# A change to a kernel

A Trainium2 kernel in raw Bass. Each change is traced through the code before it is run; then its result is given, and at the end why.

## The inputs

From the reference program:

~~~python
D_MODEL = 1024
BATCH = 1
SEQ = 256
DEPTH = 4
CHUNK = 64
N_MIXERS = 3
ALPHA = (2.0 * DEPTH) ** 0.25
BETA = (8.0 * DEPTH) ** -0.25
LN_EPS = 1e-5
RMS_EPS = 1e-5
N_SSD_LAYERS = (DEPTH + 2) // 3
N_SWA_LAYERS = (DEPTH + 1) // 3
N_CA_LAYERS = DEPTH // 3
SSD_D_INNER = 2 * D_MODEL
SSD_HEAD_DIM = 64
SSD_N_HEADS = SSD_D_INNER // SSD_HEAD_DIM
SSD_N_GROUPS = 4
SSD_HEADS_PER_GROUP = SSD_N_HEADS // SSD_N_GROUPS
SSD_D_STATE = 128
SSD_CONV = 4
SSD_CONV_DIM = SSD_D_INNER + 2 * SSD_N_GROUPS * SSD_D_STATE
SSD_IN_DIM = SSD_D_INNER + SSD_CONV_DIM + SSD_N_HEADS
SWA_N_HEADS = 16
SWA_N_KV_HEADS = 4
SWA_HEAD_DIM = D_MODEL // SWA_N_HEADS
SWA_GROUP = SWA_N_HEADS // SWA_N_KV_HEADS
SWA_WINDOW = 128
SWA_BAND_CHUNKS = SWA_WINDOW // CHUNK
SWA_IN_DIM = (SWA_N_HEADS + 2 * SWA_N_KV_HEADS) * SWA_HEAD_DIM
CA_N_HEADS = 16
CA_HEAD_DIM = D_MODEL // CA_N_HEADS
CA_PREV_CHUNKS = 8
CA_BAND = (CA_PREV_CHUNKS + 1) * CHUNK
CA_REL_CLIP = 128
MOE_N_EXPERTS = 16
~~~

The reference program's inputs, by name, type and shape:

~~~text
x: float32 [1, 256, 1024]
ssd_w_in: float32 [2, 1024, 5152]
ssd_conv_w: float32 [2, 4, 3072]
ssd_conv_b: float32 [2, 3072]
ssd_dt_bias: float32 [2, 32]
ssd_a_log: float32 [2, 32]
ssd_d_skip: float32 [2, 32]
ssd_norm_w: float32 [2, 2048]
ssd_w_out: float32 [2, 2048, 1024]
swa_w_in: float32 [1, 1024, 1536]
swa_sinks: float32 [1, 16]
swa_w_out: float32 [1, 1024, 1024]
ca_w_in: float32 [1, 1024, 3072]
ca_rel_bias: float32 [1, 16, 192]
ca_w_out: float32 [1, 1024, 1024]
router_w: float32 [1024, 16]
router_bias: float32 [16]
moe_w_gate: float32 [4, 16, 1024, 256]
moe_w_up: float32 [4, 16, 1024, 256]
moe_w_down: float32 [4, 16, 256, 1024]
ln_mix_g: float32 [4, 1024]
ln_mix_b: float32 [4, 1024]
ln_ffn_g: float32 [4, 1024]
ln_ffn_b: float32 [4, 1024]
~~~

## The kernel

This version passes the check below. Parts that the changes do not touch are left out, as marked.

~~~python
from contextlib import ExitStack
import concourse.bass as bass
from concourse import mybir
F32 = mybir.dt.float32
BF16 = mybir.dt.bfloat16
F32R = mybir.dt.float32r
I32 = mybir.dt.int32
ALU = mybir.AluOpType
ACT = mybir.ActivationFunctionType
AX = mybir.AxisListType
P = 128
D = 1024
T = 256
TT = T // P
KT = D // P
DEPTH = 4
CH = 64
ALPHA = (2.0 * DEPTH) ** 0.25
EPS = 1e-5
DI = 2 * D
NH = 32
NG = 4
HPG = NH // NG
XBC = DI + 2 * NG * 128
CT_X = DI // P
CT_BC = XBC // P
CONV = 4
AH = 16
DH = 64
KVH = 4
REL_CLIP = 128
N_REL = CH - 1 + REL_CLIP + 1
NEG = -1.0e30
NE = 16
FF = D // 4
FT = FF // P
UW = 2048
RING = 6
UPE = 3
BODY = 4
SLOT_BANKS = (2, 3, 1)
PEEL = 2
CAP = CH
PAIR = 2
E0 = 2
FILLS = 4 * NE // PAIR
SC = P + T
SSD, SWA, CA = 0, 1, 2
KINDS = [i % 3 for i in range(DEPTH)]
N_IN = {SSD: (DI + XBC) // 256, SWA: 6, CA: 12}
N_OUT = {SSD: 8, SWA: 4, CA: 4}
UNIT0 = []
PROJ0 = []
_u = _p = 0
for _k in KINDS:
    UNIT0.append(_u)
    PROJ0.append(_p)
    _u += N_IN[_k] + N_OUT[_k]
    _p += N_IN[_k]
N_UNITS = _u
def trunk(nc, a, out):
    ctx = ExitStack()
    with ctx:
        def sb(name, shape, dt=F32):
            return ctx.enter_context(nc.sbuf_tensor(name, shape, dt))
        def sem(name):
            return ctx.enter_context(nc.semaphore(name))
# ... lines 68 to 80 left out
        w_rt = sb("w_rt", [P, KT, NE])
        rt_bias = sb("rt_bias", [P, NE])
        sinks = sb("sinks", [P, AH])
        st = sb("st", [P, TT, 2, 6])
        mv = sb("mv", [P, TT, 2])
        rs = sb("rs", [P, TT])
        iota_c = sb("iota_c", [P, 2 * CAP])
        ident_r = sb("ident_r", [P, P], F32R)
        pick = sb("pick", [2 * NH, NH], F32R)
        ones_r = sb("ones_r", [P, P], F32R)
        triu_r = sb("triu_r", [P, P], F32R)
        zero = sb("zero", [1, 512], F32R)
        nwin = sb("nwin", [1, 1], I32)
        mix_ctx = ExitStack()
        xT = mix_ctx.enter_context(nc.sbuf_tensor("xT", [P, KT, T], F32))
        arena = mix_ctx.enter_context(nc.sbuf_tensor("arena", [P, 24000], F32))
        acT = mix_ctx.enter_context(nc.sbuf_tensor("acT", [2 * NH, SC], F32R))
        mix_ctx.close()
        moe_ctx = ExitStack()
        def mb(name, shape, dt=F32):
            return moe_ctx.enter_context(nc.sbuf_tensor(name, shape, dt))
        slot_tok = mb("slot_tok", [P, NE, T], BF16)
        x_hi = mb("x_hi", [P, TT, D], F32R)
        x_lo = mb("x_lo", [P, TT, D], F32R)
        w_hi = [mb(f"{n}_hi", [P, UW], F32R) for n in ("gate", "up")]
        w_lo = [mb(f"{n}_lo", [P, UW], F32R) for n in ("gate", "up")]
        w_hi.append(mb("down_hi", [P, UW], F32R))
        w_lo.append(mb("down_lo", [P, UW], F32R))
        xg = mb("xg", [P, 2, KT, PAIR, 2 * CAP], F32R)
        disp = mb("disp", [P, TT, NE, 2 * CAP], F32R)
        gates = mb("gates", [P, TT, NE, 2], F32R)
# ... lines 112 to 114 left out
        gu = mb("gu", [CAP, 512])
        sil = mb("sil", [CAP, FF])
        hbuf = mb("hbuf", [CAP, FF])
        gate_slot = mb("gate_slot", [P, NE])
        posm = mb("posm", [P, TT, NE])
        chosen = mb("chosen", [P, TT, NE], F32R)
        rt = mb("rt", [P, 20, TT, NE])
        y_hi = mb("y_hi", [P, 2, D], F32R)
        y_lo = mb("y_lo", [P, 2, D], F32R)
        moe_ctx.close()
        top = [0]
        def take(n, reset=None):
            if reset is not None:
                top[0] = reset
            top[0] += n
            assert top[0] <= 24000
            return arena[:, top[0] - n:top[0]]
        xbc = take(8 * 259, 0).rearrange("p (c t) -> p c t", t=259)
        cacc = take(4 * T).rearrange("p (c t) -> p c t", t=T)
        cv = take(CT_BC * T).rearrange("p (c t) -> p c t", t=T)
        sz = take(CT_X * T).rearrange("p (c t) -> p c t", t=T)
        xdt = take(TT * DI).rearrange("p (a c) -> p a c", a=TT)
        cbm = take(NG * SC).rearrange("p (g c) -> p g c", g=NG)
        seg = take(2 * SC).rearrange("p (g c) -> p g c", g=2)
        dec = take(2 * SC).rearrange("p (g c) -> p g c", g=2)
        mm_ = take(2 * SC).rearrange("p (g c) -> p g c", g=2)
        dts = take(8 * TT * NH).rearrange("p (n c) -> p n c", n=8)
        par_rows = xdt[:, 0, 0:4 * P].rearrange("p (j n c) -> p j n c", j=2, n=2)
        gsum = take(NG * T, 0).rearrange("p (g t) -> p g t", g=NG)
        ytmp = take(2 * T).rearrange("p (g t) -> p g t", g=2)
        sq = take(4 * T).rearrange("p (g t) -> p g t", g=4)
        assert top[0] <= 8 * 259 + 4 * T
        qT = take(8 * T, 0).rearrange("p (c t) -> p c t", t=T)
        kT = take(8 * T).rearrange("p (c t) -> p c t", t=T)
        v = take(TT * D).rearrange("p (a c) -> p a c", a=TT)
        oT = take(8 * T).rearrange("p (c t) -> p c t", t=T)
        bias = take(2 * SC).rearrange("p (g c) -> p g c", g=2)
        lg = take(2 * SC).rearrange("p (g c) -> p g c", g=2)
        pT = take(2 * SC).rearrange("p (g c) -> p g c", g=2)
        hst = take(2 * 16).rearrange("p (g c) -> p g c", g=2)
        revx = take(384)
        rel = take(N_REL)
        ps = [ctx.enter_context(nc.psum_tensor(f"ps{i}", [P, 512], F32)) for i in range(8)]
        rev_dram = nc.dram_tensor("rev_dram", (AH, CH, 384), F32, kind="Internal").ap()
        loaded = [sem(f"loaded{s}") for s in range(RING)]
        loaded_moe = [sem(f"loaded_moe{s}") for s in range(RING)]
        S = {n: sem(n) for n in (
# ... lines 162 to 166 left out
            "dt_ps", "dt_abs", "dt_exp", "dt_u", "dt_ln", "dt_sb", "cum_ps", "cum_sb", "conv_acc", "conv_done",
            "cb_ps", "cb_sb", "xs_ps", "xdt_sb", "bc_ps", "seg_sb", "dec_sb", "m_sb", "y_ps", "y2_sb", "sq_sb",
            "ss_ps", "ss_sb", "ss_root", "yn_sb",
            "bias_sb", "rel_in", "rev_sb", "rev_out", "bias_in0", "bias_in1", "s_ps", "max_sb", "exp_sb", "p_sb", "pt_ps", "pt_sb", "o_ps", "o_sb",
            "rt_ps", "rt_exp", "gates_sb", "store", "pool_step")}
        def par_cw(j, tile, k):
            return par[:, j, k * CT_BC + tile:k * CT_BC + tile + 1]
        def par_d(j, t):
            return par[:, j, 96 + t:97 + t]
        def par_cb(j, tile):
            return par[:, j, 96 + 32 + tile:97 + 32 + tile]
        def par_nw(j, t):
            return par[:, j, 96 + 64 + t:97 + 64 + t]
# ... lines 180 to 182 left out
        def used(u):
            L = max(n for n in range(DEPTH) if UNIT0[n] <= u)
            n = u - UNIT0[L]
            if n < N_IN[KINDS[L]]:
                return S["proj_ready"], PROJ0[L] + n + 1
            n -= N_IN[KINDS[L]]
            return S["out_used"], sum(N_OUT[k] for k in KINDS[:L]) + n + 1
        def slot(u):
            L = max(n for n in range(DEPTH) if UNIT0[n] <= u)
            return (u - UNIT0[L]) % RING
        def landed(u):
            return sum(slot(n) == slot(u) for n in range(u + 1))
        def landed_moe(gw, o, e, n):
            return (gw * NE + o) * (16 * UPE // RING) + 16 * ((e * UPE + n) // RING + 1)
        def down_half(t, half):
            return t.rearrange("p (f n) -> p f n", f=FT)[:, :, half * 512:half * 512 + 512]
# ... lines 199 to 201 left out
        def _(sp):
            def put(u, src, g):
                L = max(n for n in range(DEPTH) if UNIT0[n] <= u)
                n = u - UNIT0[L]
                if n >= RING:
                    sp.wait_ge(*used(u - RING))
                elif L > 0:
                    name, per = lo_sems[n % UPE]
                    sp.wait_ge(S[name], (g * NE + (E0 - 1 + n // UPE)) * per)
                dst = ring[:, slot(u), :].rearrange("p (a b) -> p a b", a=src.shape[1])
                if u == 1:
                    sp.wait_ge(S["x_in"], 16)
                sp.dma_start(dst, src).then_inc(loaded[slot(u)], 16)
            def relative_bias():
                sp.wait_ge(S["rev_out"], 16)
                sp.wait_ge(S["bias_sb"], 8)
                for h in range(AH):
                    if h >= 2:
                        sp.wait_ge(S["max_sb"], AH + h - 1)
                    b = h % 2
                    for q0, width, col in ((0, CH, 0), (CH, P, 0), (P, 3 * CH, P), (3 * CH, T, P)):
                        src = bass.AP(rev_dram.tensor, h * CH * 384 + 255 - q0, [[383, CH], [1, width]])
                        sp.dma_start(bias[q0 % P:q0 % P + CH, b, col:col + width], src).then_inc(S[f"bias_in{b}"], 16)
            def w_in_unit(w, c):
                return w.rearrange("(p k) n -> p k n", k=KT)[:, :, c:c + 256]
            def w_out_unit(w, n):
                return w[256 * n:256 * n + 256, :].rearrange("(r p) n -> p r n", r=2)
# ... lines 229 to 256 left out
                def expert(gw, o, e, n):
                    k = e * UPE + n
                    if k < RING:
                        sp.wait_ge(*used(max(u for u in range(last - RING, last) if slot(u) == k)))
                    name, per = lo_sems[n]
                    sp.wait_ge(S[name], (gw * NE + o + (E0 + e - RING // UPE + 1)) * per)
                    dst = ring[:, k % RING, :]
                    if n == 2:
                        dst = dst.rearrange("p (r n) -> p r n", r=FT)
                    sp.dma_start(dst, views[n][o + e]).then_inc(loaded_moe[k % RING], 16)
                def step(gw, o, e):
                    if e < NE:
                        expert(gw, o, e, 0)
                    if e >= 1:
                        expert(gw, o, e - 1, 2)
                    if e < NE:
                        expert(gw, o, e, 1)
                def experts(gw):
                    for e in range(PEEL):
                        step(gw, 0, e)
                    with sp.Fori(0, (NE - 2 * PEEL) // BODY) as i:
                        o = i * BODY
                        for e in range(PEEL, PEEL + BODY):
                            step(gw, o, e)
                    for e in range(NE - PEEL, NE + 1):
                        step(gw, 0, e)
# ... lines 283 to 293 left out
        def _(pe):
            def unit_wait(u):
                pe.wait_ge(loaded[slot(u)], 16 * landed(u))
            def unit(u, r):
                return ring[:, slot(u), :].rearrange("p (a b) -> p a b", a=r)
            def turn_x(n):
                if n == 0:
                    pe.wait_ge(S["x_in"], 16)
                    pe.wait_ge(S["consts"], 7)
                else:
                    pe.wait_ge(S["ln_done"], TT * n)
                for kp in range(4):
                    for k in (2 * kp, 2 * kp + 1):
                        for tt in range(TT):
                            c = (k % 2) * T + tt * P
                            t = pe.transpose(ps[kp][:, c:c + P], x[:, tt, k:D:KT], ident[:])
                    t.then_inc(S["xt_ps"], 1)
            def project_in(u, pg):
                unit_wait(u)
                if pg >= 4:
                    pe.wait_ge(S["proj_free"], pg - 3)
                w = unit(u, KT)
                for c in range(2):
                    for k in range(KT):
                        t = pe.matmul(ps[pg % 4][:, c * T:c * T + T], w[:, k, c * P:c * P + P], xT[:, k, :],
                                      start=k == 0, stop=k == KT - 1)
                return t
# ... lines 321 to 334 left out
            def parameters():
                pe.wait_ge(S["par_in"], 16 * 8)
                pe.wait_ge(S["par_rows_d"], 2)
                for j in range(2):
                    pe.transpose(ps[7][:, 176 * j:176 * j + 96], par_rows[0:96, j, 0, :], ident[0:96, 0:96])
                    t = pe.transpose(ps[7][:, 176 * j + 96:176 * j + 176], par_rows[0:80, j, 1, :], ident[0:80, 0:80])
                t.then_inc(S["par_ps"], 1)
                pe.wait_ge(S["a_exp"], 1)
                pe.matmul(ps[6][:, 0:2 * NH], ones[0:1, :], a_row[0:1, :, :].rearrange("p a b -> p (a b)"),
                          start=True, stop=True).then_inc(S["a_ps"], 1)
            def xt_wait(n):
                pe.wait_ge(S["xt_sb"], 4 * (n + 1))
            def ssd(L):
# ... lines 348 to 359 left out
                for n in range(4):
                    project_in(u0 + n, pg0 + n).then_inc(S["proj_ready"], 1)
                    if L == 0 and n == 0:
                        parameters()
                pe.wait_ge(S["dt_sb"], 2 * (j + 1))
                da = dts[:, 1, :].rearrange("p (a h) -> p a h", a=TT)
                pe.matmul(ps[5][:, 0:NH], triu[:, 0:P], da[:, 0, :], start=True, stop=True)
                pe.matmul(ps[5][:, NH:2 * NH], ones[:, :], da[:, 0, :], start=True, stop=False)
                pe.matmul(ps[5][:, NH:2 * NH], triu[:, 0:P], da[:, 1, :], start=False, stop=True)
                pe.matmul(ps[6][0:NH, 0:T], da[:, 0, :], triu[:, :], start=True, stop=False)
                pe.matmul(ps[6][0:NH, P:T], da[:, 1, :], triu[:, 0:P], start=False, stop=True)\
                    .then_inc(S["cum_ps"], 1)
                for n in range(4, 12):
# ... lines 373 to 375 left out
                for g in range(NG):
                    bt, c_t = cv[:, CT_X + g, :], cv[:, CT_X + NG + g, :]
                    pe.matmul(ps[4 + g][:, 0:T], bt[:, 0:P], c_t[:, :], start=True, stop=True)
                    pe.matmul(ps[4 + g][:, T:SC], bt[:, P:T], c_t[:, P:T], start=True, stop=True)\
                        .then_inc(S["cb_ps"], 1)
                for n in range(12, 20):
# ... lines 382 to 392 left out
                def bc(h):
                    if h == 0:
                        pe.wait_ge(S["proj_free"], pg0 + 20)
                    if h >= 3:
                        pe.wait_ge(S["seg_sb"], 2 * (j * NH + h - 2))
                    pe.matmul(ps[h % 3][:, 0:SC], pick[:, h:h + 1].to_broadcast([2 * NH, P]), acT[:, :],
                              start=True, stop=True).then_inc(S["bc_ps"], 1)
                def yh(h):
                    b = 4 + (h // 4) % 4
                    if h == 0:
                        pe.wait_ge(S["xdt_sb"], 8 * (j + 1))
                    if h % 4 == 0 and h >= 16:
                        pe.wait_ge(S["y2_sb"], j * CT_X + 2 * (h // 4 - 3))
                    pe.wait_ge(S["m_sb"], j * NH + h + 1)
                    lo = DH * (h % 2)
                    c = T * ((h % 4) // 2)
                    o = ps[b][lo:lo + DH, :]
                    pe.matmul(o[:, c:c + T], xdt[:, 0, h * DH:h * DH + DH], mm_[:, h % 2, 0:T], start=True, stop=False)
                    t = pe.matmul(o[:, c + P:c + T], xdt[:, 1, h * DH:h * DH + DH], mm_[:, h % 2, T:SC],
                                  start=False, stop=True)
                    t.then_inc(S["y_ps"], 1)
                def sumsq(g):
                    if g >= 1:
                        pe.wait_ge(S["ss_sb"], j * NG + g)
                    for c in range(4):
                        pe.wait_ge(S["sq_sb"], j * CT_X + 4 * g + c + 1)
                        t = pe.matmul(ps[3][:, (g % 2) * T:(g % 2) * T + T], ones[:, :], sq[:, c, :],
                                      start=c == 0, stop=c == 3)
                    t.then_inc(S["ss_ps"], 1)
                bc(0)
                bc(1)
                for h in range(NH):
                    if h + 2 < NH:
                        bc(h + 2)
                    yh(h)
                    if h % 8 == 3 and h >= 8:
                        sumsq(h // 8 - 1)
                def ready(ct):
                    if ct == 0:
                        pe.wait_ge(S["y2_sb"], CT_X * (j + 1))
                    if ct == 1:
                        sumsq(NG - 1)
                    pe.wait_ge(S["yn_sb"], j * CT_X + ct + 1)
                project_out(L, sz, CT_X, ready)
            def attention(L):
                m = att[L]
                kind = KINDS[L]
                pg0, u0 = PROJ0[L], UNIT0[L]
                xt_wait(2 * L)
                nqk = 5 if kind == SWA else 8
                for n in range(nqk):
# ... lines 444 to 455 left out
                def heads(h):
                    kvh = h // (AH // KVH) if kind == SWA else h
                    lo = DH * (h % 2)
                    kc = kvh if kind == SWA else h // 2
                    return lo, kvh, kc
                def scores(h):
                    lo, kvh, kc = heads(h)
                    b = h % 2
                    if h >= 2:
                        pe.wait_ge(S["max_sb"], AH * m + h - 1)
                    q = qT[lo:lo + DH, h // 2, :]
                    k = kT[lo:lo + DH, kc, :]
                    pe.matmul(ps[b][:, 0:P], q[:, 0:P], k[:, 0:P], start=True, stop=True)
                    pe.matmul(ps[b][:, P:SC], q[:, P:T], k[:, :], start=True, stop=True).then_inc(S["s_ps"], 1)
                def turn_p(h):
                    b = 2 + h % 2
                    pe.wait_ge(S["p_sb"], AH * m + h + 1)
                    if h >= 2:
                        pe.wait_ge(S["pt_sb"], AH * m + h - 1)
                    pe.transpose(ps[b][:, 0:P], lg[:, h % 2, 0:P], ident[:])
                    pe.transpose(ps[b][:, P:2 * P], lg[:, h % 2, P:2 * P], ident[:])
                    pe.transpose(ps[b][:, 2 * P:SC], lg[:, h % 2, 2 * P:SC], ident[:]).then_inc(S["pt_ps"], 1)
                def pv(h):
                    lo, kvh, kc = heads(h)
                    b = 4 + (h // 4) % 4
                    pe.wait_ge(S["pt_sb"], AH * m + h + 1)
                    c = T * ((h % 4) // 2)
                    o = ps[b][lo:lo + DH, :]
                    pe.matmul(o[:, c:c + T], v[:, 0, kvh * DH:kvh * DH + DH], pT[:, h % 2, 0:T], start=True, stop=False)
                    pe.matmul(o[:, c + P:c + T], v[:, 1, kvh * DH:kvh * DH + DH], pT[:, h % 2, T:SC],
                              start=False, stop=True).then_inc(S["o_ps"], 1)
                scores(0)
                scores(1)
# ... lines 489 to 495 left out
            def moe(L, g):
# ... lines 497 to 517 left out
                def gather(bank, kp, pair):
                    for k in (2 * kp, 2 * kp + 1):
                        o = ps[bank][:, (k % 2) * T:(k % 2) * T + T].rearrange("p (e m c) -> p e m c", e=PAIR, m=2)
                        for part, src in enumerate((x_hi, x_lo)):
                            for tt in range(TT):
                                t = pe.matmul(o[:, :, part, :], src[:, tt, k:D:KT], disp[:, tt, pair, 0:CAP],
                                              start=tt == 0, stop=tt == TT - 1)
                    t.then_inc(S["fill_ps"], 1)
                def gate_up(gw, o, e):
                    E = gw * NE + o + (E0 + e)
# ... lines 528 to 543 left out
                def turn_h(gw, o, e):
                    pe.wait_ge(S["consts"], 7)
                    pe.wait_ge(S["h_sb"], gw * NE + o + (E0 + e))
                    for f in range(FT):
                        t = pe.transpose(ps[0][:, f * CAP:f * CAP + CAP], hbuf[:, f * P:f * P + P], ident[0:CAP, 0:CAP])
                    t.then_inc(S["ht_ps"], 1)
                def down(gw, o, e):
                    E = gw * NE + o + (E0 + e)
# ... lines 552 to 562 left out
                def combine(gw, o, e):
                    E = gw * NE + o + (E0 + e)
                    pe.wait_ge(S["sel_tok"], E + 1)
                    for half in range(2):
                        pe.wait_ge(S["ylo_sb"], 2 * E + half + 1)
                        for tt in range(TT):
                            for y in (y_hi, y_lo):
                                t = pe.matmul(ps[4 + 2 * tt + half][:, :], sel[:, e % 2, tt * P:tt * P + P],
                                              y[:, e % 2, half * 512:half * 512 + 512], start=False, stop=False,
                                              skip_group_check=True)
                    t.then_inc(S["comb_ps"], 1)
# ... lines 574 to 639 left out
        def _(act):
            steps = [0]
            def link(ins):
                steps[0] += 1
                ins.then_inc(S["act_step"], 1)
                act.wait_ge(S["act_step"], steps[0])
# ... lines 646 to 655 left out
            def xt_evac(n):
                for kp in range(4):
                    act.wait_ge(S["xt_ps"], 4 * n + kp + 1)
                    act.activation(xT[:, 2 * kp:2 * kp + 2, :], ps[kp][:, :].rearrange("p (a t) -> p a t", a=2), ACT.Copy)\
                        .then_inc(S["xt_sb"], 1)
            def norm(n):
                for tt in range(TT):
                    act.wait_ge(S["ln_stats"], TT * n + tt + 1)
                    act.activation(rs[:, tt:tt + 1], mv[:, tt, 1:2], ACT.Sqrt).then_inc(S["ln_root"], 1)
            def ssd(L):
                j = occ[L]
                pg0 = PROJ0[L]
                def silu_conv(n):
                    t0 = 2 * order[n][1]
                    act.wait_ge(S["conv_acc"], j * 12 + n + 1)
                    for c in range(2):
                        act.activation(cv[:, t0 + c, :], cacc[:, 2 * (n % 2) + c, :], ACT.Silu, bias=par_cb(j, t0 + c))\
                            .then_inc(S["conv_done"], 1)
                def softplus_exp():
                    act.wait_ge(S["dt_abs"], 2 * j + 2)
                    act.activation(dts[:, 2, :], dts[:, 3, :], ACT.Exp).then_inc(S["dt_exp"], 1)
                def softplus_ln():
                    act.wait_ge(S["dt_u"], j + 1)
                    act.activation(dts[:, 5, :], dts[:, 4, :], ACT.Ln).then_inc(S["dt_ln"], 1)
# ... lines 680 to 683 left out
                    if n >= 4:
                        act.wait_ge(S["conv_acc"], j * 12 + n - 3)
                    s = 2 * (n % 4)
                    act.activation(xbc[:, s:s + 2, 3:259], ps[(pg0 + n) % 4][:, :].rearrange("p (a t) -> p a t", a=2),
                                   ACT.Copy).then_inc(S["proj_free"], 1)
                    if n >= 1:
                        silu_conv(n - 1)
                silu_conv(11)
                for n in range(12, 20):
                    act.wait_ge(S["proj_ready"], pg0 + n + 1)
                    t0 = 2 * order[n][1]
                    act.activation(sz[:, t0:t0 + 2, :], ps[(pg0 + n) % 4][:, :].rearrange("p (a t) -> p a t", a=2),
                                   ACT.Silu).then_inc(S["proj_free"], 1)
                for h in range(NH):
                    act.wait_ge(S["seg_sb"], 2 * (j * NH + h + 1))
                    if h >= 2:
                        act.wait_ge(S["m_sb"], j * NH + h - 1)
                    act.activation(dec[:, h % 2, :], seg[:, h % 2, :], ACT.Exp).then_inc(S["dec_sb"], 1)
                    if h % 4 == 1 and h >= 4:
                        square(j, h // 4 - 1)
                for g in range(NG - 1):
                    root(j, g)
                square(j, 7)
                root(j, NG - 1)
            def root(j, g):
                act.wait_ge(S["ss_sb"], NG * j + g + 1)
                act.activation(gsum[:, g, :], gsum[:, g, :], ACT.Sqrt).then_inc(S["ss_root"], 1)
            def square(j, q):
                for c in (2 * q, 2 * q + 1):
                    act.wait_ge(S["y2_sb"], j * CT_X + c + 1)
                    if c >= 4:
                        act.wait_ge(S["ss_ps"], j * NG + c // 4)
                    act.activation(sq[:, c % 4, :], sz[:, c, :], ACT.Square).then_inc(S["sq_sb"], 1)
            def attention(L):
                m = att[L]
                kind = KINDS[L]
                pg0 = PROJ0[L]
                scale = float(DH) ** -0.5
                for n in range(4):
                    act.wait_ge(S["proj_ready"], pg0 + n + 1)
                    act.activation(qT[:, 2 * n:2 * n + 2, :], ps[(pg0 + n) % 4][:, :].rearrange("p (a t) -> p a t", a=2),
                                   ACT.Copy, scale=scale).then_inc(S["proj_free"], 1)
                if kind == SWA:
                    act.wait_ge(S["proj_ready"], pg0 + 5)
                    bank = ps[(pg0 + 4) % 4]
                    for g in range(KVH):
                        src = bank[DH * (g % 2):DH * (g % 2) + DH, (g // 2) * T:(g // 2) * T + T]
                        for half in range(2):
                            ins = act.activation(kT[DH * half:DH * half + DH, g, :], src, ACT.Copy)
                            if g == KVH - 1 and half == 1:
                                ins.then_inc(S["proj_free"], 1)
                    nv = 5
# ... lines 736 to 747 left out
                for h in range(AH):
# ... lines 749 to 757 left out
                    if h >= 2:
                        act.wait_ge(S["o_ps"], AH * m + h - 1)
                    act.activation(pT[:, b, :], ps[2 + b][:, 0:SC], ACT.Copy).then_inc(S["pt_sb"], 1)
                    if h % 4 == 3:
                        act.wait_ge(S["o_ps"], AH * m + h + 1)
# ... lines 763 to 765 left out
            def gate_high(gw, o, e):
                act.wait_ge(loaded_moe[e * UPE % RING], landed_moe(gw, o, e, 0))
                for s in range(2):
                    c = slice(s * UW // 2, (s + 1) * UW // 2)
                    act.wait_ge(S["gate_used"], (gw * NE + o) * 2 + (2 * (E0 + e) + s - 1))
                    act.activation(w_hi[0][:, c], ring[:, e * UPE % RING, c], ACT.Copy).then_inc(S["gate_hi"], 1)
            def down_high(gw, o, e, half):
                act.wait_ge(loaded_moe[(e * UPE + 2) % RING], landed_moe(gw, o, e, 2))
                act.wait_ge(S["yp_ps"], (gw * NE + o) * 2 + (2 * (E0 + e) + half - 1))
                act.activation(down_half(w_hi[2][:, :], half), down_half(ring[:, (e * UPE + 2) % RING, :], half), ACT.Copy)\
                    .then_inc(S["down_hi"], 1)
            def moe(L, g):
# ... lines 778 to 783 left out
                def fill_evac(gw, o, n, buf, kp, bank):
                    act.wait_ge(S["fill_ps"], gw * FILLS + o * 2 + (n + 1))
                    act.activation(xg[:, buf, 2 * kp:2 * kp + 2, :, :].rearrange("p k e c -> p (k e c)"),
                                   ps[bank][:, :], ACT.Copy).then_inc(S["fill_sb"], 1)
                def step(gw, o, e):
                    E = gw * NE + o + (E0 + e)
# ... lines 790 to 842 left out
            act.wait_ge(S["par_in"], 16 * 8)
            act.activation(a_row[0:1, :, :], a_row[0:1, :, :], ACT.Exp).then_inc(S["a_exp"], 1)
            g = 0
            for L in range(DEPTH):
# ... lines 847 to 858 left out
        def _(dve):
            steps = [0]
            def link(ins):
                steps[0] += 1
                ins.then_inc(S["dve_step"], 1)
                dve.wait_ge(S["dve_step"], steps[0])
# ... lines 865 to 872 left out
            for j in range(2):
                dve.tensor_copy(par_rows[0:CT_X, j, 1, :].rearrange("c (r q) -> c r q", r=2),
                                d_rows[:, j, :].unsqueeze(2).to_broadcast([CT_X, 2, DH])).then_inc(S["par_rows_d"], 1)
            dve.wait_ge(S["par_ps"], 1)
            dve.tensor_copy(par[:, :, :].rearrange("p j c -> p (j c)"), ps[7][:, 0:2 * 176]).then_inc(S["par_sb"], 1)
            dve.wait_ge(S["a_ps"], 1)
            dve.tensor_copy(a_bc[:, :, :].rearrange("p a b -> p (a b)"), ps[6][:, 0:2 * NH]).then_inc(S["a_sb"], 1)
            def norm(n):
                if n == 0:
                    dve.wait_ge(S["x_in"], 16)
                for tt in range(TT):
                    for half in range(2):
                        c = slice(half * 512, half * 512 + 512)
                        dve.scalar_tensor_tensor(x[:, tt, c], x[:, tt, c], ALPHA, ps[4 + 2 * tt + half][:, :],
                                                 ALU.mult, ALU.add).then_inc(S["res_done"], 1)
                for tt in range(TT):
                    for half in range(2):
# ... lines 890 to 896 left out
                for tt in range(TT):
# ... lines 898 to 902 left out
                    dve.scalar_tensor_tensor(x[:, tt, :], x[:, tt, :], rs[:, tt:tt + 1], ln_gb[:, 1, :],
                                             ALU.mult, ALU.add).then_inc(S["ln_done"], 1)
            def ssd(L):
                j = occ[L]
# ... lines 907 to 910 left out
                dve.wait_ge(S["dt_abs"], 2 * j + 1)
                dve.scalar_tensor_tensor(dts[:, 3, :], dts[:, 6, :], -2.0, pre, ALU.mult, ALU.add).then_inc(S["dt_abs"], 1)
                dve.wait_ge(S["dt_exp"], j + 1)
                dve.tensor_scalar(dts[:, 4, :], dts[:, 2, :], 1.0, None, ALU.add).then_inc(S["dt_u"], 1)
# ... lines 915 to 947 left out
                dve.tensor_copy(dts[:, 7, :], ps[5][:, 0:TT * NH]).then_inc(S["cum_sb"], 1)
                for lo_c, hi_c, src in ((0, T, 0), (T, SC, P)):
                    dve.tensor_copy(acT[0:NH, lo_c:hi_c], ps[6][0:NH, src:T])
                    link(dve.tensor_copy(acT[NH:2 * NH, lo_c:hi_c], ps[6][0:NH, src:T]))
                for lo_c, hi_c, src in ((0, T, 0), (T, SC, P)):
                    ins = dve.tensor_tensor(acT[NH:2 * NH, lo_c:hi_c], ps[6][0:NH, src:T], acT[NH:2 * NH, lo_c:hi_c].bitcast(F32),
                                            ALU.subtract)
# ... lines 955 to 957 left out
                for g in range(NG):
                    dve.wait_ge(S["cb_ps"], NG * j + g + 1)
                    dve.tensor_tensor(cbm[:, g, 0:T], ps[4 + g][:, 0:T], triu[:, :], ALU.mult)
                    dve.tensor_tensor(cbm[:, g, T:SC], ps[4 + g][:, T:SC], triu[:, 0:P], ALU.mult).then_inc(S["cb_sb"], 1)
                dt_v = dts[:, 0, :].rearrange("p (a h) -> p a h", a=TT)
                for q in range(8):
                    tt, c4 = q % 2, q // 2
                    dve.wait_ge(S["xs_ps"], 8 * j + q + 1)
                    dve.tensor_tensor(xdt[:, tt, 512 * c4:512 * c4 + 512].rearrange("p (h c) -> p h c", c=DH),
                                      ps[4 + q % 4][:, :].rearrange("p (h c) -> p h c", c=DH),
                                      dt_v[:, tt, 8 * c4:8 * c4 + 8].unsqueeze(2).to_broadcast([P, 8, DH]), ALU.mult)\
                        .then_inc(S["xdt_sb"], 1)
                def gating(c):
                    dve.wait_ge(S["y_ps"], j * NH + 4 * (c // 2) + 4)
                    link(dve.scalar_tensor_tensor(ytmp[:, c % 2, :], cv[:, c, :], par_d(j, c),
                                                  ps[4 + (c // 2) % 4][:, (c % 2) * T:(c % 2) * T + T], ALU.mult, ALU.add))
                    dve.tensor_tensor(sz[:, c, :], ytmp[:, c % 2, :], sz[:, c, :], ALU.mult).then_inc(S["y2_sb"], 1)
                def mean_square(g):
                    dve.wait_ge(S["ss_ps"], NG * j + g + 1)
                    dve.tensor_scalar(gsum[:, g, :], ps[3][:, (g % 2) * T:(g % 2) * T + T], 1.0 / (DI // NG), EPS,
                                      ALU.mult, ALU.add).then_inc(S["ss_sb"], 1)
                def group_norm(g):
                    dve.wait_ge(S["ss_root"], NG * j + g + 1)
                    link(dve.reciprocal(gsum[:, g, :], gsum[:, g, :]))
                    for c in range(4 * g, 4 * g + 4):
                        dve.scalar_tensor_tensor(sz[:, c, :], sz[:, c, :], par_nw(j, c), gsum[:, g, :],
                                                 ALU.mult, ALU.mult).then_inc(S["yn_sb"], 1)
                acs = dts[:, 7, :].rearrange("p (a h) -> p a h", a=TT)
                dve.wait_ge(S["cum_sb"], 2 * (j + 1))
                for h in range(NH):
                    dve.wait_ge(S["bc_ps"], j * NH + h + 1)
                    if h >= 2:
                        dve.wait_ge(S["dec_sb"], j * NH + h - 1)
                    dve.tensor_scalar(seg[:, h % 2, 0:T], ps[h % 3][:, 0:T], acs[:, 0, h:h + 1], 0.0,
                                      ALU.subtract, ALU.min).then_inc(S["seg_sb"], 1)
                    dve.tensor_scalar(seg[:, h % 2, T:SC], ps[h % 3][:, T:SC], acs[:, 1, h:h + 1], 0.0,
                                      ALU.subtract, ALU.min).then_inc(S["seg_sb"], 1)
                    if h % 4 == 1 and h >= 4:
                        gating(2 * (h // 4) - 2)
                        gating(2 * (h // 4) - 1)
                    if h in (15, 23, 31):
                        mean_square(h // 8 - 1)
                gating(14)
                gating(15)
                group_norm(0)
                mean_square(NG - 1)
                for g in range(1, NG):
                    group_norm(g)
            def attention(L):
                m = att[L]
                kind = KINDS[L]
# ... lines 1009 to 1014 left out
                for h in range(AH):
# ... lines 1016 to 1021 left out
                    else:
                        dve.wait_ge(S[f"bias_in{b}"], 16 * 4 * (h // 2 + 1))
                        bsrc, mul = bias[:, b, :], 1.0
                    if kind == CA and h == 0:
                        dve.wait_ge(S["bias_sb"], 8)
                    if h >= 2:
                        dve.wait_ge(S["pt_ps"], AH * m + h - 1)
                    link(dve.scalar_tensor_tensor(lg[:, b, :], bsrc, mul, ps[b][:, 0:SC], ALU.mult, ALU.add))
                    dve.tensor_reduce(hst[:, b, 6:7], lg[:, b, 0:P], AX.X, ALU.max)
                    link(dve.tensor_reduce(hst[:, b, 7:8], lg[:, b, P:SC], AX.X, ALU.max))
                    if kind == SWA:
                        dve.tensor_scalar(hst[:, b, 0:2], hst[:, b, 6:8], sinks[:, h:h + 1], -1.0, ALU.max, ALU.mult)\
                            .then_inc(S["max_sb"], 1)
                    else:
                        dve.tensor_scalar(hst[:, b, 0:2], hst[:, b, 6:8], -1.0, None, ALU.mult).then_inc(S["max_sb"], 1)
                    dve.wait_ge(S["exp_sb"], AH * m + h + 1)
                    if kind == SWA:
# ... lines 1039 to 1043 left out
            def low(gw, o, e, n):
                for s in range(2):
                    c = slice(s * UW // 2, (s + 1) * UW // 2)
                    dve.wait_ge(S[("gate_hi", "up_hi")[n]], (gw * NE + o) * 2 + (2 * (E0 + e) + s + 1))
                    dve.tensor_tensor(w_lo[n][:, c], ring[:, (e * UPE + n) % RING, c], w_hi[n][:, c].bitcast(F32),
                                      ALU.subtract).then_inc(S[("gate_lo", "up_lo")[n]], 1)
            def up_high(gw, o, e):
                dve.wait_ge(loaded_moe[(e * UPE + 1) % RING], landed_moe(gw, o, e, 1))
                for s in range(2):
                    c = slice(s * UW // 2, (s + 1) * UW // 2)
                    dve.wait_ge(S["up_used"], (gw * NE + o) * 2 + (2 * (E0 + e) + s - 1))
                    dve.tensor_copy(w_hi[1][:, c], ring[:, (e * UPE + 1) % RING, c]).then_inc(S["up_hi"], 1)
            def moe(L, g):
                R = lambda n: rt[:, n, :, :]
# ... lines 1058 to 1075 left out
                def one_hot(dst, src, w, tmp, c):
                    rk = rank[:, NE - w:NE].unsqueeze(1).to_broadcast([P, TT, w])
                    link(dve.tensor_reduce(m1[:, c:c + TT], src, AX.X, ALU.max))
                    link(dve.tensor_tensor(dst, src, m1[:, c:c + TT].unsqueeze(2).to_broadcast([P, TT, w]), ALU.is_equal))
                    link(dve.tensor_tensor(tmp, dst, rk, ALU.mult))
                    link(dve.tensor_reduce(m1[:, c + TT:c + 2 * TT], tmp, AX.X, ALU.max))
                    link(dve.tensor_tensor(dst, tmp, m1[:, c + TT:c + 2 * TT].unsqueeze(2).to_broadcast([P, TT, w]), ALU.is_equal))
# ... lines 1083 to 1112 left out
                def y_low(gw, o, e, half):
                    E = gw * NE + o + (E0 + e)
                    c = slice(half * 512, half * 512 + 512)
                    dve.wait_ge(S["yhi_sb"], 2 * E + half + 1)
                    dve.tensor_tensor(y_lo[:, e % 2, c], ps[1 + half][:, :], y_hi[:, e % 2, c].bitcast(F32), ALU.subtract)\
                        .then_inc(S["ylo_sb"], 1)
                def step(gw, o, e):
                    E = gw * NE + o + (E0 + e)
# ... lines 1121 to 1136 left out
                    if e < NE:
                        dve.wait_ge(S["sil_sb"], E + 1)
                        dve.scalar_tensor_tensor(hbuf[:, :], sil[:, :], gate_slot[0:CAP, bass.ds(o + e, 1)],
                                                 gu[:, FF:2 * FF], ALU.mult, ALU.mult).then_inc(S["h_sb"], 1)
                    if e >= 1:
                        y_low(gw, o, e - 1, 1)
# ... lines 1143 to 1150 left out
                def one_hot_slots(experts):
                    n = experts.stop - experts.start
                    dve.tensor_tensor(disp[:, :, experts, :],
                                      posm[:, :, experts].unsqueeze(3).to_broadcast([P, TT, n, 2 * CAP]),
                                      iota_c[:, :].unsqueeze(1).unsqueeze(1).to_broadcast([P, TT, n, 2 * CAP]), ALU.is_equal)\
                        .then_inc(S["disp_sb"], 1)
# ... lines 1157 to 1191 left out
        def _(pool):
# ... lines 1193 to 1203 left out
            pool.affine_select(out=triu[:, :], in_=triu[:, :], compare_op=ALU.is_ge, fill=0.0, base=0,
                               pattern=[[1, T]], channel_multiplier=-1).then_inc(S["consts"], 1)
            pool.iota(iota_c[:, :], pattern=[[0, 2], [1, CAP]], base=0, channel_multiplier=0, allow_small_or_imprecise_dtypes=True).then_inc(S["consts"], 1)
            pool.iota(rank[:, :], pattern=[[-1, NE]], base=NE, channel_multiplier=0, allow_small_or_imprecise_dtypes=True).then_inc(S["consts"], 1)
            def gains(n):
                if n > 0:
                    pool.wait_ge(S["ln_done"], TT * n)
                g, b = ("ln_mix_g", "ln_mix_b") if n % 2 == 0 else ("ln_ffn_g", "ln_ffn_b")
                for i, w in enumerate((g, b)):
                    pool.dma_start(ln_gb[:, i, :], a[w][n // 2:n // 2 + 1, :].to_broadcast([P, D])).then_inc(S["lngb_in"], 16)
            def ssd(L):
                j = occ[L]
                for h in range(NH):
                    pool.wait_ge(S["dec_sb"], j * NH + h + 1)
                    pool.wait_ge(S["cb_sb"], NG * (j + 1))
                    if h >= 2:
                        pool.wait_ge(S["y_ps"], j * NH + h - 1)
                    pool.tensor_tensor(mm_[:, h % 2, :], dec[:, h % 2, :], cbm[:, h // HPG, :], ALU.mult)\
                        .then_inc(S["m_sb"], 1)
            def mask(rows, b, cols, at):
                pool.memset(bias[rows, b, cols], NEG).then_inc(S["bias_sb"], 1)
                pool.wait_ge(S["bias_sb"], at)
            def swa():
                pool.wait_ge(S["ln_done"], TT * 2)
                pool.iota(lg[:, 0, 0:P], pattern=[[-1, P]], base=0, channel_multiplier=1, allow_small_or_imprecise_dtypes=True)
                pool.iota(lg[:, 0, P:SC], pattern=[[-1, T]], base=P, channel_multiplier=1, allow_small_or_imprecise_dtypes=True).then_inc(S["pool_step"], 1)
                pool.wait_ge(S["pool_step"], 2)
                pool.tensor_scalar(lg[:, 1, :], lg[:, 0, :], 0.0, -2.0, ALU.max, ALU.mult).then_inc(S["pool_step"], 1)
                pool.wait_ge(S["pool_step"], 3)
                pool.tensor_tensor(bias[:, 0, :], lg[:, 0, :], lg[:, 1, :], ALU.add).then_inc(S["pool_step"], 1)
                pool.wait_ge(S["pool_step"], 4)
                mask(slice(0, CH), 0, slice(CH, P), 1)
                mask(slice(0, CH), 0, slice(P + 3 * CH, SC), 2)
                mask(slice(0, P), 0, slice(P, P + CH), 3)
                mask(slice(CH, P), 0, slice(P + CH, P + 2 * CH), 4)
            def ca():
                pool.wait_ge(S["ln_done"], TT * 4)
                pool.dma_start(rel[0:AH, :], a["ca_rel_bias"][0]).then_inc(S["rel_in"], 16)
                for b in range(2):
                    mask(slice(0, CH), b, slice(CH, P), 5 + 2 * b)
                    mask(slice(0, CH), b, slice(P + 3 * CH, SC), 6 + 2 * b)
                pool.wait_ge(S["rev_sb"], 1)
                pool.dma_start(rev_dram, revx[0:AH, :].unsqueeze(1).to_broadcast([AH, CH, 384])).then_inc(S["rev_out"], 16)
            def moe(L, g):
                pool.wait_ge(S["nwin_sb"], L + 1)
                g1 = pool.snap(g + pool.value_load(nwin[0:1, 0:1], min_val=1, max_val=T // CAP))
                with pool.Fori(g, g1) as gw:
                    with pool.Fori(0, NE // BODY) as i:
                        for b in range(BODY):
                            for half in range(2):
                                pool.wait_ge(S["down_hi"], (gw * NE + i * BODY) * 2 + (2 * (E0 + b) + half + 1))
                                w, hi, lo = (down_half(t, half)
                                             for t in (ring[:, (b * UPE + 2) % RING, :], w_hi[2][:, :], w_lo[2][:, :]))
                                pool.tensor_tensor(lo, w, hi.bitcast(F32), ALU.subtract).then_inc(S["down_lo"], 1)
                return g1
# ... lines 1259 to 1272 left out
_INS = ["x", "ssd_w_in", "ssd_conv_w", "ssd_conv_b", "ssd_dt_bias", "ssd_a_log", "ssd_d_skip", "ssd_norm_w", "ssd_w_out",
        "swa_w_in", "swa_sinks", "swa_w_out", "ca_w_in", "ca_rel_bias", "ca_w_out", "router_w", "router_bias",
        "moe_w_gate", "moe_w_up", "moe_w_down", "ln_mix_g", "ln_mix_b", "ln_ffn_g", "ln_ffn_b"]
def kernel(**inputs):
# ... lines 1277 to 1282 left out
    for name in _INS:
        arr = _np.ascontiguousarray(inputs[name])
        arrays[f"in_{name}"] = arr
        aps[name] = nc.dram_tensor(f"in_{name}", arr.shape, _mybir.dt.from_np(arr.dtype), kind="ExternalInput").ap()
    out = nc.dram_tensor("out", (T, D), _mybir.dt.float32, kind="ExternalOutput").ap()
# ... lines 1288 to 1291 left out
~~~

## The check

Each version is built for the chip and then run in the instruction-level simulator with its race detector on. The run must end, and the outputs must be finite and agree with the reference within bounds. A version can fail by a data race, a semaphore race, a deadlock, NaN or inf, wrong values, a read of memory that it has not written, or a refusal by the build. The simulator fills memory that was never written with NaN and refuses most reads of bytes that still belong to an earlier tile. The race detector takes semaphore waits and drains, with what follows from them, as order. Queue order serves between TensorE's matmuls and transposes, except in the row-tile case below; on another engine it does not order a compute instruction's write after an earlier compute instruction's read, whatever the distance. It also counts as data races, when nothing orders them, two engines on one PSUM bank and 32-partition quadrant, reads included; two matmuls from different row tiles of one tiling mode into one bank and quadrant; and two Pool instructions in which different Q7 cores both read or both write the same 16 partitions, the cores being counted from each operand's start partition. A wait on an engine's compute instruction covers its earlier compute instructions. Most reads of SBUF or PSUM bytes last written under another tensor's name are refused, padding included.

## Change 1, to the kernel above

~~~diff
--- before.py
+++ after.py
@@ -19,6 +19,7 @@
 EPS = 1e-5
 DI = 2 * D
 NH = 32
+HB = 4
 NG = 4
 HPG = NH // NG
 XBC = DI + 2 * NG * 128
@@ -44,6 +45,7 @@
 PAIR = 2
 E0 = 2
 FILLS = 4 * NE // PAIR
+ARENA = 26400
 SC = P + T
 SSD, SWA, CA = 0, 1, 2
 KINDS = [i % 3 for i in range(DEPTH)]
@@ -93,7 +95,7 @@
         nwin = sb("nwin", [1, 1], I32)
         mix_ctx = ExitStack()
         xT = mix_ctx.enter_context(nc.sbuf_tensor("xT", [P, KT, T], F32))
-        arena = mix_ctx.enter_context(nc.sbuf_tensor("arena", [P, 24000], F32))
+        arena = mix_ctx.enter_context(nc.sbuf_tensor("arena", [P, ARENA], F32))
         acT = mix_ctx.enter_context(nc.sbuf_tensor("acT", [2 * NH, SC], F32R))
         mix_ctx.close()
         moe_ctx = ExitStack()
@@ -127,7 +129,7 @@
             if reset is not None:
                 top[0] = reset
             top[0] += n
-            assert top[0] <= 24000
+            assert top[0] <= ARENA
             return arena[:, top[0] - n:top[0]]
         xbc = take(8 * 259, 0).rearrange("p (c t) -> p c t", t=259)
         cacc = take(4 * T).rearrange("p (c t) -> p c t", t=T)
@@ -135,9 +137,9 @@
         sz = take(CT_X * T).rearrange("p (c t) -> p c t", t=T)
         xdt = take(TT * DI).rearrange("p (a c) -> p a c", a=TT)
         cbm = take(NG * SC).rearrange("p (g c) -> p g c", g=NG)
-        seg = take(2 * SC).rearrange("p (g c) -> p g c", g=2)
-        dec = take(2 * SC).rearrange("p (g c) -> p g c", g=2)
-        mm_ = take(2 * SC).rearrange("p (g c) -> p g c", g=2)
+        seg = take(HB * SC).rearrange("p (g c) -> p g c", g=HB)
+        dec = take(HB * SC).rearrange("p (g c) -> p g c", g=HB)
+        mm_ = take(HB * SC).rearrange("p (g c) -> p g c", g=HB)
         dts = take(8 * TT * NH).rearrange("p (n c) -> p n c", n=8)
         par_rows = xdt[:, 0, 0:4 * P].rearrange("p (j n c) -> p j n c", j=2, n=2)
         gsum = take(NG * T, 0).rearrange("p (g t) -> p g t", g=NG)
@@ -407,8 +409,8 @@
                     lo = DH * (h % 2)
                     c = T * ((h % 4) // 2)
                     o = ps[b][lo:lo + DH, :]
-                    pe.matmul(o[:, c:c + T], xdt[:, 0, h * DH:h * DH + DH], mm_[:, h % 2, 0:T], start=True, stop=False)
-                    t = pe.matmul(o[:, c + P:c + T], xdt[:, 1, h * DH:h * DH + DH], mm_[:, h % 2, T:SC],
+                    pe.matmul(o[:, c:c + T], xdt[:, 0, h * DH:h * DH + DH], mm_[:, h % HB, 0:T], start=True, stop=False)
+                    t = pe.matmul(o[:, c + P:c + T], xdt[:, 1, h * DH:h * DH + DH], mm_[:, h % HB, T:SC],
                                   start=False, stop=True)
                     t.then_inc(S["y_ps"], 1)
                 def sumsq(g):
@@ -425,7 +427,7 @@
                     if h + 2 < NH:
                         bc(h + 2)
                     yh(h)
-                    if h % 8 == 3 and h >= 8:
+                    if h % 8 == 4 and h >= 8:
                         sumsq(h // 8 - 1)
                 def ready(ct):
                     if ct == 0:
@@ -696,9 +698,9 @@
                                    ACT.Silu).then_inc(S["proj_free"], 1)
                 for h in range(NH):
                     act.wait_ge(S["seg_sb"], 2 * (j * NH + h + 1))
-                    if h >= 2:
-                        act.wait_ge(S["m_sb"], j * NH + h - 1)
-                    act.activation(dec[:, h % 2, :], seg[:, h % 2, :], ACT.Exp).then_inc(S["dec_sb"], 1)
+                    if h >= HB:
+                        act.wait_ge(S["m_sb"], j * NH + h - HB + 1)
+                    act.activation(dec[:, h % HB, :], seg[:, h % HB, :], ACT.Exp).then_inc(S["dec_sb"], 1)
                     if h % 4 == 1 and h >= 4:
                         square(j, h // 4 - 1)
                 for g in range(NG - 1):
@@ -986,11 +988,11 @@
                 dve.wait_ge(S["cum_sb"], 2 * (j + 1))
                 for h in range(NH):
                     dve.wait_ge(S["bc_ps"], j * NH + h + 1)
-                    if h >= 2:
-                        dve.wait_ge(S["dec_sb"], j * NH + h - 1)
-                    dve.tensor_scalar(seg[:, h % 2, 0:T], ps[h % 3][:, 0:T], acs[:, 0, h:h + 1], 0.0,
+                    if h >= HB:
+                        dve.wait_ge(S["dec_sb"], j * NH + h - HB + 1)
+                    dve.tensor_scalar(seg[:, h % HB, 0:T], ps[h % 3][:, 0:T], acs[:, 0, h:h + 1], 0.0,
                                       ALU.subtract, ALU.min).then_inc(S["seg_sb"], 1)
-                    dve.tensor_scalar(seg[:, h % 2, T:SC], ps[h % 3][:, T:SC], acs[:, 1, h:h + 1], 0.0,
+                    dve.tensor_scalar(seg[:, h % HB, T:SC], ps[h % 3][:, T:SC], acs[:, 1, h:h + 1], 0.0,
                                       ALU.subtract, ALU.min).then_inc(S["seg_sb"], 1)
                     if h % 4 == 1 and h >= 4:
                         gating(2 * (h // 4) - 2)
@@ -1216,9 +1218,9 @@
                 for h in range(NH):
                     pool.wait_ge(S["dec_sb"], j * NH + h + 1)
                     pool.wait_ge(S["cb_sb"], NG * (j + 1))
-                    if h >= 2:
-                        pool.wait_ge(S["y_ps"], j * NH + h - 1)
-                    pool.tensor_tensor(mm_[:, h % 2, :], dec[:, h % 2, :], cbm[:, h // HPG, :], ALU.mult)\
+                    if h >= HB:
+                        pool.wait_ge(S["y_ps"], j * NH + h - HB + 1)
+                    pool.tensor_tensor(mm_[:, h % HB, :], dec[:, h % HB, :], cbm[:, h // HPG, :], ALU.mult)\
                         .then_inc(S["m_sb"], 1)
             def mask(rows, b, cols, at):
                 pool.memset(bias[rows, b, cols], NEG).then_inc(S["bias_sb"], 1)
~~~

### Trace

1. Hunks in order.
 - `HB = 4` and `ARENA = 26400` are new constants. `arena` and the assert in `take` use the second.
 - `seg`, `dec`, `mm_` grow from 2 to HB slots of 384 floats, which moves `dts`. `acT` moves because `arena` grows.
 - `yh` reads `mm_[:, h % HB, ..]`.
 - PE issues `sumsq` at `h % 8 == 4` instead of 3.
 - ACT writes `dec[:, h % HB]`, reads `seg[:, h % HB]`, and waits `m_sb` at `j * NH + h - HB + 1` from h = 4.
 - DVE writes `seg[:, h % HB]` and waits `dec_sb` at the same form of count.
 - Pool writes `mm_[:, h % HB]`, reads `dec[:, h % HB]`, and waits `y_ps` in that form.

2. Arena offsets in floats. `xbc` ends at 2072, `cacc` 3096, `cv` 9240, `sz` 13336, `xdt` 17432, `cbm` 18968. Now `seg` ends at 20504, `dec` 22040, `mm_` 23576, `dts` 24088. That exceeds 24000 and fits 26400, so the assert holds. The attention layout restarts at 0 and ends at 11104, below all the moved buffers.

3. Does SBUF still fit? The mix overlay is 8192 + 105600 + 1536 = 115328 bytes per partition. The printed moe tensors alone sum to about 130 KB: 8192 + 16384 for `slot_tok` and `x_hi`/`x_lo`, 49152 for the weights, 32768 for `xg` and `disp`, 16384 for `y_hi`/`y_lo`, plus the small ones. The contexts are closed and overlaid, so the larger one sets the peak. The arena's growth of 9600 bytes stays below it.

4. Which moe bytes do the moved tensors now cover? From the overlay base, `xT` ends at 8192, so `seg` spans 84064 to 90208, `dec` to 96352, `mm_` to 102496, `dts` to 104544. `xg` spans 73728 to 90112 and `disp` 90112 to 106496. `acT` moves to 113792, among the small tensors around `gate_slot` and `rt`, or nearby. Lines 112 to 114 are left out, so its exact neighbour cannot be fixed.

5. Could a moe write or read be unordered with these? In layer 3, `seg` is written after `bc_ps`, which PE issues after its gathers and after waiting on `ln_done`. `dec` follows `seg_sb`, and `mm_` follows `dec_sb`. `acT` is written after PE's cumulative-sum matmuls, whose `dt_sb` wait follows the norm's `ln_done` chain. DVE's earlier moe work is covered by `ln_done`. In the other direction, PE's last read of `mm_` and `acT` precedes `y_ps`, which `gating(15)` waits on before DVE enters the norm and the moe. The printed chain orders both.

6. Is a read under another name possible? Each slot of `seg`, `dec` and `mm_` is written over all SC columns in the same head before it is read. In layer 0, h = 0 to 3 writes slots 0 to 3 before their readers wait on `seg_sb`, `dec_sb` and `m_sb`. The printed moe tensors that can lie under `acT` are scratch of one moe call; the lines that initialise some are left out (moe, slots). Nothing printed shows a constant there: `iota_c`, `ident_r`, `pick` and `zero` are all `sb` tensors.

7. Slot reuse on DVE. At h = 4, j = 0, it waits `dec_sb` >= 1: ACT has finished head 0, the reader of `seg` slot 0. At h = 17 the count is 14, heads 0 to 13, and slot 1 was last head 13. At h = 31 it is 28, heads 0 to 27, and slot 3 was head 27. With j = 1, h = 4, it is 33, which is layer 3's head 0. Exact each time.

8. Slot reuse on ACT and Pool. ACT at h = 4 waits `m_sb` >= 1, so Pool has read `dec` slot 0; at h = 31 it waits 28. Pool at h = 4 waits `y_ps` >= 1, so `yh(0)` has read `mm_` slot 0; at h = 31 it waits 28. `yh(h)` still waits `m_sb` >= `j * NH + h + 1`, its own head. The three semaphores have one incrementing engine each, so no count is met by a foreign increment.

9. Did the tighter waits order anything else? `bc(h)` reuses bank h % 3 and waits `seg_sb` >= 2(h - 2), i.e. both DVE reads of head h - 3; that wait stays. The y banks 4 to 7 are reused from h = 16 under `y2_sb` >= 2(h//4 - 3): at h = 16 that is 2, after gating(0) and (1) read bank 4. `ytmp[:, c % 2]` is protected by the `link` of gating(c + 1), whose wait covers gating(c)'s read. None of these leaned on the depth of two.

10. The moved `sumsq`: does it close a cycle? sumsq(0) now follows yh(12), with bc(14) already issued. It needs `sq_sb` >= 4: ACT's square(0) at h = 5 and square(1) at h = 9. Those need `y2_sb` 4 from DVE at h = 9, which needs `y_ps` 8, already past. yh(12) itself needs `m_sb` 13, hence `dec_sb` 13.

11. ACT at h = 13 issues `dec` for head 13 and then square(2), which waits `ss_ps` >= 1. Head 12's exponent precedes that wait, so Pool can produce `m_sb` 13, yh(12) runs and sumsq(0) follows. A move past yh(13) would also have had head 13's exponent in hand. No cycle here.

12. Middle and last. sumsq(1) after yh(20) needs `ss_sb` 1, given by DVE at h = 15, whose bc(15) was issued at PE's h = 13, right after sumsq(0). It needs `sq_sb` 8 from ACT's h = 13 and 17; square(4) at h = 21 waits `ss_ps` 2, and yh(20) needs only exponent 20. sumsq(2) after yh(28) needs `ss_sb` 2 from DVE at h = 23 and `sq_sb` 12 from ACT's h = 25; square(6) at h = 29 waits `ss_ps` 3. DVE's mean_square(2) at h = 31 needs bc(31), issued at PE's h = 29 after sumsq(2). All progress.

13. `ps[3]` and `sq`. sumsq(g) waits `ss_sb` >= g, so DVE's read of bank 3 ends before PE writes again. square(2) overwrites `sq` slot 0 only after `ss_ps` 1. The tail, sumsq(3) in `ready(1)`, is unchanged.

14. Engine rules: Pool still takes SBUF operands only, and only free-dimension slots changed, so partitions, dtypes and start quadrants are as before.

15. Weighing: no fault is found. The riskiest new accesses are Pool's write of `mm_[:, h % HB]`, closed by `pool.wait_ge(S["y_ps"], j * NH + h - HB + 1)`, and the shifted `acT` over partly unseen moe tensors. The forecast is a pass.

Verdict before the run: it passes the check (chance of passing: 87 in 100).

### Result

The version passed the check.

## Why change 1 passed

A near version deadlocked:

~~~text
DeadlockException: Deadlock detected!
simulate(): machine quiescent with 42 timeline(s) still parked — deadlock:
  core 0 I-100: parked on SemWait { wait: SyncWait { sync_type: semaphore, id: 128, ant_name: Some("out_used"), wait_mode: sem_ge_imm, wait_value: Some(1), wait_reg: None }, receive_overhead_ns: 0 }
  core 0 I-11230: parked on SemWait { wait: SyncWait { sync_type: semaphore, id: 194, ant_name: Some("ss_ps"), wait_mode: sem_ge_imm, wait_value: Some(1), wait_reg: None }, receive_overhead_ns: 7 }
[cut]
~~~

From that version to this one:

~~~diff
--- before.py
+++ after.py
@@ -428,5 +428,5 @@
                         bc(h + 2)
                     yh(h)
-                    if h % 8 == 6 and h >= 8:
+                    if h % 8 == 4 and h >= 8:
                         sumsq(h // 8 - 1)
                 def ready(ct):
~~~

The delicate place is where PE issues `sumsq`. PE runs its queue in order, so everything after `yh(h)` waits for head h's product.

On ACT, head 13 is followed by `square(j, 2)`. There c = 4 gives `act.wait_ge(S["ss_ps"], j * NG + c // 4)`, so ACT waits for 1, which only `sumsq(0)` raises.

With `if h % 8 == 4 and h >= 8:`, `sumsq(0)` follows `yh(12)`. That needs `m_sb` 13, and so `dec_sb` 13. ACT issues head 12's exponent, and head 13's too, before it parks. The other operand, `sq_sb` 4, comes from ACT's h = 5 and 9. The later trips repeat this: `yh(20)` before `square(4)` at h = 21, and `yh(28)` before `square(6)` at h = 29.

The near version's `h % 8 == 6` put `sumsq(0)` behind `yh(14)`. That needs `m_sb` 15 and so the exponent of head 14, which ACT issues only after `square(2)`. I-11230, parked on `ss_ps` >= 1, is that ACT wait or DVE's in `mean_square(0)` at h = 15, which asks for the same count; the cut message names no engine, and only `sumsq(0)` can release either. I-100, on `out_used` >= 1, is likely the weight loader waiting for an output projection that never starts.

Four slots of `dec` and `mm_` do not help, since ACT's program order is what blocks. The rule comes from the code; the message supports it.

On a chip. No chip run of this version is shown, and a pass in the simulator leaves that open.

The trace in hindsight. The forecast was right. Steps 10 to 12 decided it: they place the `ss_ps` wait of square(2) after head 13's exponent, do the same for square(4) and square(6), and show that `yh(12)`, `yh(20)` and `yh(28)` need no exponent that ACT issues after the wait for the sum that follows them.

The offsets, the overlay bytes, the slot counts and the wait values all recount as stated.

Step 4 and part of step 6 rested on left-out lines for what lies under the moved `acT`. Part of step 5 also leaned on the partly left-out chain behind `dt_sb` and `ln_done`. The pass settles both doubts for the simulator only.

To carry over. When a matmul group is moved later in an in-order queue, list what the instructions now ahead of it need, and check that none of it is issued, on another engine, after a wait for a count that needs that same group's increment.
